# A change to a kernel

A Trainium2 kernel in raw Bass. Each change is traced through the code before it is run; then its result is given, and at the end why.

## The inputs

From the reference program:

~~~python
D_MODEL = 1024
BATCH = 1
SEQ = 256
DEPTH = 2
GRID_W = 64
HEAD_DIM = 128
ATTN_WIDTH = D_MODEL
N_HEADS = ATTN_WIDTH // HEAD_DIM
N_KV_HEADS = 2
GROUP = N_HEADS // N_KV_HEADS
KV_WIDTH = N_KV_HEADS * HEAD_DIM
Q_BLOCK = 128
ROPE_THETA = 10000.0
ROPE_HALF = HEAD_DIM // 2
POOL_WINDOWS = (2, 4, 8, 16)
N_POOL_GROUPS = 4
POOL_WIDTH = D_MODEL // 2
POOL_GROUP_DIM = POOL_WIDTH // N_POOL_GROUPS
IN_COLS = ATTN_WIDTH + 2 * KV_WIDTH + POOL_WIDTH + 2 * D_MODEL
N_PEER_HEADS = 8
PEER_QUERY_DIM = 512
SUBKEY_DIM = PEER_QUERY_DIM // 2
N_KEYS = 128
N_EXPERTS = N_KEYS * N_KEYS
PEER_TOPK = 16
TOKEN_BLOCK = 128
N_ADA = 6
EPS = 1e-6
DEPTH_2 = 4
N_MIXERS = 3
HEAD_DIM_2 = 64
ROT_DIM = HEAD_DIM_2 // 4
ROPE_THETA_2 = 500000.0
NORM_EPS = 1e-6
D_FF = 4 * D_MODEL
DIFF_HEADS = D_MODEL // (2 * HEAD_DIM_2)
DIFF_QK_WIDTH = DIFF_HEADS * 2 * HEAD_DIM_2
DIFF_V_DIM = 2 * HEAD_DIM_2
DIFF_IN = 2 * DIFF_QK_WIDTH + DIFF_HEADS * DIFF_V_DIM
DENSE_Q_BLOCK = 128
MOBA_TOPK = 3
def setup_inputs(seed=0):
    out = dict(first_inputs(seed))
    for name, value in second_inputs(seed + 1).items():
        if name != "x":
            out[name + "_2"] = value
    return out
def setup_inputs(seed=0):
    import zlib
    import numpy as np
    out = dict(_drawn_inputs(seed))
    spreads = {}
    factors = {'q_norm_w': 8.0,
     'k_norm_w': 8.0,
     'pool_scale': 2.972,
     'mlp_norm_g_2': 3.204,
     'diff_lam_q2_2': 4.059,
     'diff_subln_g_2': 3.852,
     'swa_b_in_2': 25.668,
     'swa_sinks_2': 18.377,
     'final_norm_g_2': 7.86}
    for name, (base, spread) in spreads.items():
        noise = np.random.default_rng([zlib.crc32(name.encode()), seed]).standard_normal(out[name].shape)
        drawn = base * np.exp(spread * noise) if base else spread * noise
        out[name] = __import__('jax').numpy.asarray(drawn.astype(out[name].dtype))
    for name, factor in factors.items():
        out[name] = (out[name] * factor).astype(out[name].dtype)
    return out
~~~

## The kernel

This version passes the check below. Parts that the changes do not touch are left out, as marked.

~~~python
from contextlib import ExitStack
import concourse.bass as bass
import numpy as np
from concourse import mybir
F32 = mybir.dt.float32
F32R = mybir.dt.float32r
I32 = mybir.dt.int32
U32 = mybir.dt.uint32
ALU = mybir.AluOpType
ACT = mybir.ActivationFunctionType
AX = mybir.AxisListType.X
P = 128
D = 1024
S = 256
NT = S // P
KC = D // P
UC = 512
RING = 4
RING2 = 2
NPC = 4
# ... lines 21 to 72 left out
        lo = np.clip(tok - w // 2, 0, S)
        hi = np.clip(tok + w // 2, 0, S)
        m = ((k >= lo[:, None]) & (k < hi[:, None])) / (hi - lo)[:, None].astype(np.float64) - np.eye(S)
        pools.append(m.T.reshape(NT, P, S))
    put("pool", np.stack(pools).astype(np.float32).transpose(2, 0, 1, 3))
    put("inv", np.broadcast_to((np.float32(500000.0) ** (-np.arange(0, ROT, 2, dtype=np.float32) / np.float32(ROT))).astype(np.float32), (P, 8)))
    put("iota", np.broadcast_to(np.arange(16, dtype=np.float32), (P, 16)))
    row = np.arange(P)
    put("m8", (row[:, None, None] % 8 == np.arange(8)[None, :, None]) & np.ones((1, 1, 16), bool))
    put("g16", row[:, None] // 8 == np.arange(16)[None, :])
    put("m32", np.arange(32)[None, None, :] == 8 * np.arange(4)[None, :, None] + row[:, None, None] // 16)
    return t
class Mixer:
    def __init__(self, nsub, join, width, vcol, kshare, vshare, nblk, scale, mask):
        self.nsub, self.join, self.width, self.vcol = nsub, join, width, vcol
        self.kshare, self.vshare, self.nblk, self.scale, self.mask = kshare, vshare, nblk, scale, mask
        self.nout = nsub // join
    def score_operands(self, s):
        if self.nsub == 8:
            return s, 8 + s // self.kshare, 0, 128
        c = s % 2
        return s // 2, 8 + s // self.kshare, 64 * c, 64 * c + 64
    def head_at(self, i, lag):
        d = i - self.join - lag
        return d // self.join if d >= 0 and d % self.join == 0 and d // self.join < self.nout else None
    def keys(self, t):
        return S if self.mask == "zero" else (t + 1) * P
    def blocks(self):
        return [(kt, t) for kt in range(NT) for t in range(NT) if kt * P < self.keys(t)]
    def v_at(self, o):
        c = self.vcol + self.width * (o // self.vshare)
        return c, c + self.width
GQA = Mixer(8, 1, 128, 1280, 4, 4, 10, 128.0 ** -0.5, "zero")
DIFF = Mixer(16, 2, 128, 2048, 2, 1, 16, 0.125, "causal")
MOBA = Mixer(16, 1, 64, 2048, 2, 1, 16, 0.125, "causal")
# ... lines 108 to 114 stand in the diff
        self.ring = ring
        self.unit = 0
        self.lin = 0
        self.tr = 0
        self.norm = 0
        self.xn = 0
        self.x = 0
        self.xh = 0
        self.sc = 0
        self.out = 0
        self.pn = 0
        self.slot = [0] * ring
    def next_slot(self):
        s = self.unit % self.ring
        self.unit += 1
        self.slot[s] += 1
        return s, 16 * self.slot[s]
FIRST_UNITS = ([(("ada", 4), 2), (("in", 1), 1), (("ada", 5), 3), (("in", 2), 0), (("ada", 6), 2),
                (("in", 3), 1), (("ada", 7), 3), (("in", 4), 0), (("in", 5), 1), (("ada", 8), 2), (("in", 6), 0),
                (("ada", 9), 3), (("in", 7), 1)])
# ... lines 135 to 140 stand in the diff
SUMS = [("ada", 4), ("ada", 5), ("ada", 6), ("ada", 7), ("ada", 8), ("ada", 9), ("mix", 0), ("mix", 1), ("mix", 2),
        ("ada", 10), ("ada", 11), ("mix", 3)]
SUM_AT = {u: q for q, u in enumerate(SUMS)}
def unit_table():
    at, n = {}, [0] * RING
    for u, slot in FIRST_UNITS + LATER_UNITS:
        n[slot] += 1
        at[u] = (slot, 16 * n[slot])
    return at
UNIT_AT = unit_table()
FIRST_ADA = [("ada", n) for n in range(4, 10)]
INS1 = ["x", "c", "ada_w", "ada_b", "norm_mix_w", "w_in", "q_norm_w", "k_norm_w", "w_attn_o",
        "pool_mix_w", "pool_scale", "w_pool_o", "w_out", "norm_ffn_w", "w_query", "sub_keys",
        "expert_u", "expert_v", "final_norm_w"]
INS2 = ["positions_2", "attn_norm_g_2", "mlp_norm_g_2", "diff_w_in_2", "diff_w_out_2",
        "diff_lam_q1_2", "diff_lam_k1_2", "diff_lam_q2_2", "diff_lam_k2_2", "diff_subln_g_2",
        "moba_w_in_2", "moba_w_out_2", "swa_w_in_2", "swa_b_in_2", "swa_sinks_2", "swa_w_out_2",
        "mlp_w_up_2", "mlp_w_down_2", "final_norm_g_2"]
def program(nc, T, out):
    with ExitStack() as ctx:
        def sb(name, shape, dt=F32):
            return ctx.enter_context(nc.sbuf_tensor(name, shape, dt))
        def sem(name):
            return ctx.enter_context(nc.semaphore(name))
        ctx.enter_context(nc.allow_non_contiguous_dma(reason="small parameter vectors"))
        const = sb("const", [P, CRES])
        def cst(name):
            lo, hi = COFF[name]
            return const[:, lo:hi]
        ident = cst("ident")
        x = sb("x_res", [P, NT, D])
        xn = sb("xn", [P, NT, D])
        xT_at = nc.sbuf_base
        xT = sb("xT", [P, KC, S])
        tokb_at = nc.sbuf_base
        tokb = sb("tokb", [P, NT, D])
# ... lines 177 to 273 left out
        def split_tensor(name, shape, at):
            return nc.alloc_sbuf_tensor_at(name, shape, F32R, offset=at)
# ... lines 276 to 316 left out
        tr_used = sem("transposes_copied")
# ... lines 318 to 324 left out
        qk_ready = sem("qk_ready")
# ... lines 326 to 393 left out
        cleared = [ld, sk_ld, mix_ld, [s_par, s_wide, s_poolw, x_ready, n_sq, n_rec, n_rstd,
                   xn_ready, tr_done, tr_used, lin_done, lin_used, p_tr, p_col, s_ada,
                   acc_ready, qk_ready, hn_sq, hn_rs, sc_done, sc_used, sm_max,
# ... lines 397 to 402 left out
        def wait_loop(eng, s, value, alone=False):
            eng.wait_ge(s, value)
            if alone and not isinstance(value, int):
                eng.sem_inc(waits_met, 1)
        def layer_end(eng, l):
            eng.sem_inc(arrive, 1)
# ... lines 409 to 411 left out
        def _(sp):
# ... lines 413 to 436 left out
            for l in range(DEPTH):
# ... lines 438 to 522 left out
                sp.sem_inc(go, 1)
            C = Counts(RING2)
            C.slot[0] = -1
            for i, m in enumerate(MIXERS2):
                slot = i // 3
                if m is DIFF:
# ... lines 529 to 557 left out
                with sp.Fori(0, 3) as r:
                    for k, src in enumerate((down[2 * r], up[2 * r + 2], down[2 * r + 1], up[2 * r + 3])):
                        wait_loop(sp, lo_ready, 16 * r + NPC * (u0 + k - RING2 + 1))
                        at = (u0 + k) % RING2
                        dst = ring[:, at, :, :].rearrange("p k n -> p (k n)")
                        sp.dma_start(dst.rearrange("p (k n) -> p k n", k=KC if k % 2 else 4), src).then_inc(ld[at], 16)
# ... lines 564 to 571 left out
        def _(pe):
            def tr_group(C, srcs):
                if C.tr >= 2:
                    pe.wait_ge(tr_used, C.tr - 1)
                for n, src in enumerate(srcs):
                    mm = pe.transpose(psT[:, C.tr % 2, n * P:(n + 1) * P], src, ident)
                mm.then_inc(tr_done, 1)
                C.tr += 1
# ... lines 580 to 597 left out
            def linear_by_k(C, lhs, kc, rhs, at):
# ... lines 599 to 601 left out
                for k in range(kc):
                    at(k)
# ... lines 604 to 608 left out
            def head_columns(C, b0, ready):
                pe.wait_ge(qk_ready, ready)
                for b in range(b0, b0 + 8, 2):
                    if b0:
                        pe.wait_ge(tr_used, C.tr - 3)
# ... lines 614 to 617 left out
                    C.tr += 1
            def swa_columns(C, b):
                for n in range(4):
                    blk, t = b + n // 2, n % 2
                    src = xn[:, t, (blk - 8) * P:(blk - 7) * P] if b == 8 else proj[:, t, blk * P:(blk + 1) * P]
                    mm = pe.transpose(swa_bank(b)[:, n * P:(n + 1) * P], src, ident)
                mm.then_inc(tr_done, 1)
                C.tr += 1
# ... lines 626 to 629 left out
            def first_linear(C, n, at):
# ... lines 631 to 633 left out
                for p in range(NPC):
                    at(p)
# ... lines 636 to 645 left out
            def gqa_columns(C, b, free=None):
                if free is not None:
                    pe.wait_ge(tr_used, free)
# ... lines 649 to 652 left out
                C.tr += 1
            def attention(C, m, v_piece=None, late=None, v_at=DENSE_AT):
                if v_piece is not None:
                    v_piece(0)
                pe.wait_ge(tr_used, C.tr)
                for i in range(m.nsub + 4):
                    if v_piece is not None and i in v_at:
                        v_piece(v_at[i])
                    if late is not None:
                        late(i)
                    if i < m.nsub:
                        g = C.sc + i
                        qb, kb, lo, hi = m.score_operands(i)
                        if g >= 2:
                            pe.wait_ge(sc_used, g - 1)
                        for t in range(NT):
                            n = m.keys(t)
                            mm = pe.matmul(psS[:, g % 2, t * S:t * S + n], qkT[lo:hi, qb, t * P:(t + 1) * P],
                                           qkT[lo:hi, kb, 0:n], start=True, stop=True)
                        mm.then_inc(sc_done, 1)
                    o = m.head_at(i, 2)
                    if o is not None:
                        g = C.out + o
                        pe.wait_ge(*((ex_done, C.sc + o + 1) if m.join == 1 else (pn_done, C.pn + o + 1)))
                        if g >= 2:
                            pe.wait_ge(pt_copied, g - 1)
                        for n, (kt, t) in enumerate(m.blocks()):
                            mm = pe.transpose(psT[:, g % 2, n * P:(n + 1) * P],
                                              pr[:, g % 2, t, kt * P:(kt + 1) * P], ident)
                        mm.then_inc(pt_done, 1)
                    o = m.head_at(i, 3)
                    if o is not None:
                        if v_piece is not None and o * m.width in (0, UC):
                            pe.wait_ge(lin_used, C.lin - (o == 0))
                        values(C, m, o)
                C.sc += m.nsub
                C.out += m.nout
                C.pn += m.nout if m.join == 2 else 0
            def values(C, m, o):
# ... lines 692 to 695 left out
                a, b = m.v_at(o)
# ... lines 697 to 728 left out
            with pe.Fori(0, DEPTH) as l:
# ... lines 730 to 732 left out
                C.tr = 0
                norm(C)
                def sums_in(n):
                    def at(p):
# ... lines 737 to 740 left out
                    return at
# ... lines 742 to 761 left out
                pe.wait_ge(qk_ready, 1)
# ... lines 763 to 765 left out
                for i in range(3):
                    gqa_columns(C, 2 + 2 * i, C.tr - 1 if i < 2 else None)
                pe.wait_ge(lin_used, C.lin)
                attention(C, GQA)
                pe.wait_ge(pt_copied, C.out)
                pe.wait_ge(pv_used, 4)
                tr0 = C.tr
# ... lines 773 to 777 left out
                def heads_at(k):
                    if k % 2 == 0:
                        pe.wait_ge(tr_used, tr0 + k // 2 + 1)
# ... lines 781 to 793 left out
                tr1 = C.tr
# ... lines 795 to 802 left out
                def rest_merged(k):
                    if k % 2 == 0:
                        pe.wait_ge(tr_used, tr1 + k // 2 + 1)
# ... lines 806 to 818 left out
                pe.wait_ge(tr_used, C.tr)
# ... lines 820 to 886 left out
                pe.sem_inc(v_free, NSET)
# ... lines 888 to 918 left out
            pe.wait_ge(p_col, 1)
            def row_groups(C, first, used=None):
                if used is None:
                    pe.wait_ge(x_ready, 1)
                else:
                    pe.wait_ge(lin_used, used)
                for k in range(2 * first, 2 * first + 4, 2):
                    tr_group(C, [x[:, t, (k + b) * P:(k + b + 1) * P] for b in range(2) for t in range(NT)])
            def linear2(cols, tr0=None, between=None):
                for p in range(NPC):
                    if tr0 is not None:
                        pe.wait_ge(tr_used, tr0 + p + 1)
                    linear_piece(cols, p)
                    if between is not None:
                        between(p)
            def linear_piece(cols, p):
                pair = 2 * (C.lin % 2)
                if p == 0 and C.lin >= 2:
                    pe.wait_ge(lin_used, C.lin - 1)
                pe.wait_ge(lo_ready, NPC * C.unit + p + 1)
                for t in range(NT):
                    for kk in range(2):
                        k = 2 * p + kk
                        tok = slice(t * P, (t + 1) * P)
                        w = [ws[:, p, q, kk * cols:(kk + 1) * cols] for q in range(2)]
                        mm = three(lin[:, pair + t, 0:cols], (xh[:, k, tok], xl[:, k, tok]), w,
                                   k == 0, k == KC - 1)
                mm.then_inc(pc_used, 1)
                if p == NPC - 1:
                    C.next_slot()
                    C.lin += 1
            for i, m in enumerate(MIXERS2):
                if i == 0:
                    row_groups(C, 0)
                tr0, lin0 = C.tr - 2, C.lin
                def second_half(p):
# ... lines 955 to 965 stand in the diff
                    linear2(UC)
                    pe.wait_ge(qk_ready, QK_BASE[i] + 1)
                    swa_columns(C, 8)
                    linear2(256)
# ... lines 970 to 976 stand in the diff
                        linear2(UC)
                    head_columns(C, 0, QK_BASE[i] + 1)
                    linear2(UC)
                    head_columns(C, 8, QK_BASE[i] + 2)
                    attention(C, m, lambda p: linear_piece(UC, p), v_at=SPREAD_AT if m is DIFF else DENSE_AT)
                pe.wait_ge(pt_copied, C.out)
                pe.wait_ge(pv_used, C.out)
                pe.wait_ge(tok_ready, i + 1)
                tr1 = C.tr
                def head_group(g):
                    tr_group(C, [tokb[:, t, (2 * g + b) * P:(2 * g + b + 1) * P] for b in range(2) for t in range(NT)])
                def later_heads(p):
                    if p < 2:
                        head_group(2 + p)
                head_group(0)
                head_group(1)
                linear2(UC, tr1, later_heads)
                lin1 = C.lin
                def first_half(p):
                    if p == 1:
                        row_groups(C, 0, lin1)
                linear2(UC, None, first_half)
                tr2 = C.tr - 2
                ub = i * 8
                def up(n, b, q0):
                    if not (isinstance(n, int) and n + ub < 2):
                        wait_loop(pe, rl_done, n + (ub - 1))
                    for p in range(NPC):
                        wait_loop(pe, lo_ready, q0 + (p + 1))
                        for k in range(KC):
                            w = [ws[:, p, q, k * P:(k + 1) * P] for q in range(2)]
                            mm = three((psS, psT)[b][:, p // 2, (p % 2) * S:(p % 2 + 1) * S], w,
                                       (xh[:, k, :], xl[:, k, :]), k == 0, k == KC - 1)
                        mm.then_inc(pc_used, 1)
                def first_up(q0):
                    if ub:
                        pe.wait_ge(rl_done, ub - 1)
                    for kh in range(2):
                        for p in range(NPC):
                            if kh == 0:
                                pe.wait_ge(lo_ready, q0 + p + 1)
                            if p == 0:
                                pe.wait_ge(tr_used, tr2 + 2 + 2 * kh)
# ... lines 1020 to 1068 left out
        def _(act):
# ... lines 1070 to 1092 left out
            def attention(C, m, beside=None):
                for i in range(m.nsub + 2):
                    if beside is not None:
                        beside(i)
                    if m.head_at(i, 1) is not None:
                        g = C.out + m.head_at(i, 1)
                        act.wait_ge(pt_done, g + 1)
                        if g >= 2:
                            act.wait_ge(pv_done, g - 1)
                        n = P * len(m.blocks())
                        act.activation(pT[:, g % 2, :, :].rearrange("p a s -> p (a s)")[:, 0:n], psT[:, g % 2, 0:n],
                                       ACT.Copy).then_inc(pt_copied, 1)
                    if i < m.nsub:
                        g = C.sc + i
                        act.wait_ge(*((sm_max, i + 1) if m is SWA else (sc_used, g + 1)))
                        o = C.out + i // m.join
                        if m.join == 1:
                            if o >= 2:
                                act.wait_ge(pt_done, o - 1)
                        elif i >= 4:
                            act.wait_ge(pn_done, C.pn + i // 2 - 1)
                        for t in range(NT):
                            if m.join == 1:
                                to = pr[:, g % 2, t, 0:m.keys(t)]
                            else:
                                to = pair_exp(i, t)[:, 0:m.keys(t)]
                            low = (st[:, 12 + 2 * (g % 2) + t:13 + 2 * (g % 2) + t] if m is SWA else smax[:, g % 2, t:t + 1])
                            a = act.activation(to, sm[:, g % 2, t, 0:m.keys(t)], ACT.Exp, bias=low, scale=-1.0,
                                               accum_out=esum[:, i, t:t + 1])
                        if m is SWA:
                            a = act.activation(esink[:, i, :], st[:, 12 + 2 * (g % 2):14 + 2 * (g % 2)],
                                               ACT.Exp, bias=sinks[:, i:i + 1])
                        a.then_inc(ex_done, 1)
                C.sc += m.nsub
                C.out += m.nout
                C.pn += m.nout if m.join == 2 else 0
# ... lines 1129 to 1131 left out
            with act.Fori(0, DEPTH) as l:
# ... lines 1133 to 1136 left out
                def first_high(n, p):
# ... lines 1138 to 1144 left out
                    act.activation(part(p, 0, "flat", D), raw_unit(slot)[:, p * D:(p + 1) * D], ACT.Copy).then_inc(hi_ready, 1)
# ... lines 1146 to 1181 left out
                attention(C, GQA)
                act.activation(st[:, 11:12], cst("iota")[:, 0:1], ACT.Sqrt)
                C.x += 1
                act.wait_ge(tr_used, 4 + 5 + 4 + 4)
# ... lines 1186 to 1205 left out
                act.wait_ge(tr_used, 6 * KC // 2 + 1)
# ... lines 1207 to 1245 left out
            def high_at(slot, landed, q0, kind, w, first=False, pieces=range(NPC)):
                if pieces[0] == 0:
                    wait_loop(act, *((in0_ld, 16 * DEPTH + 16) if isinstance(landed, int) and landed == 0 else (ld[slot], landed)))
                for p in pieces:
                    if not first:
                        wait_loop(act, pc_used, q0 + (p + 1 - NPC))
                    act.activation(part(p, 0, kind, w), raw_piece(slot, p, kind, w), ACT.Copy).then_inc(hi_ready, 1)
            def high(kind="flat", w=D):
                q0 = NPC * C.unit
                slot, landed = C.next_slot()
                high_at(slot, landed, q0, kind, w, first=(q0 == 0))
            def high_with_xT(C, gains, kind="flat", w=D):
                q0 = NPC * C.unit
                slot, landed = C.next_slot()
                high_at(slot, landed, q0, kind, w, first=(q0 == 0), pieces=range(0, 2))
                xT_high(C, gains, 0, 4)
                high_at(slot, landed, q0, kind, w, first=(q0 == 0), pieces=range(2, NPC))
                xT_high(C, gains, 4, KC)
            def xT_high(C, gains, k0=0, k1=KC):
                for k in range(k0, k1, 2):
                    act.wait_ge(tr_done, C.tr + 1)
                    if gains is None:
                        a = act.activation(xh[:, k:k + 2, :].rearrange("p k s -> p (k s)"), psT[:, C.tr % 2, :], ACT.Copy)
                    else:
                        for b in range(2):
                            a = act.activation(xh[:, k + b, :], psT[:, C.tr % 2, b * S:(b + 1) * S], ACT.Copy,
                                               scale=gains[:, k + b:k + b + 1])
                    a.then_inc(xh_ready, 1)
                    C.tr += 1
            for i, m in enumerate(MIXERS2):
                if m is DIFF:
                    act.wait_ge(lam_x, 3 * (i // 3) + 1)
                    act.activation(st[:, 8:10], st[:, 6:8], ACT.Exp).then_inc(lam_x, 1)
                n_in, widths = (4, [2 * cols for _, cols in SWA_UNITS]) if m is SWA else (6, [D] * 6)
                high_with_xT(C, pcol[:, 8 * i:8 * i + 8], w=widths[0])
                row_squares(C)
                row_rstd(C, i)
                def projected(n, done):
                    act.wait_ge(pc_used, done)
                    pair = 2 * (C.lin % 2)
                    for t in range(NT):
                        a = act.activation(proj[:, t, n * UC:(n + 1) * UC], lin[:, pair + t, :], ACT.Copy, scale=st[:, 4 + t:5 + t])
                    a.then_inc(lin_used, 1)
                    C.lin += 1
                C.tr += m.nblk // 2
                for n in range(1, n_in):
                    high(w=widths[n])
                    if m is not SWA:
                        projected(n - 1, NPC * (C.unit - 1))
                if m is SWA:
                    C.lin += n_in
                v_done = NPC * C.unit
                o_slot, o_landed = C.next_slot()
# ... lines 1299 to 1307 stand in the diff
                if m is DIFF:
                    act.activation(st[:, 62:63], cst("iota")[:, 1:2], ACT.Sqrt)
                    act.wait_ge(hn_sq, i // 3 + 1)
                    act.activation(st[:, 44:60], st[:, 24:40], ACT.Sqrt).then_inc(hn_rs, 1)
                xT_high(C, None if m is not DIFF else pcol[:, 64 + 8 * (i // 3):72 + 8 * (i // 3)])
                high()
                C.x += 1
                C.lin += 2
                high_with_xT(C, pcol[:, 32 + 8 * i:40 + 8 * i], "block")
                row_squares(C)
                ub = i * 8
                def relu(n, b):
                    wait_loop(act, pc_used, (2 * n - 1) * NPC + (q + NPC) if not isinstance(n, int) else q + (NPC if n == 0 else 2 * n * NPC))
                    if not (isinstance(n, int) and n + ub < 2):
                        wait_loop(act, a_done, n + (ub - 1))
                    act.activation(rl(b), (psS, psT)[b][:, :, :].rearrange("p b n -> p (b n)"), ACT.Relu).then_inc(rl_done, 1)
                def act_high(n, b):
                    wait_loop(act, sq_done, n + (ub + 1))
                    act.activation(a_s[:, b, 0, :], rl(b), ACT.Copy).then_inc(ahi_done, 1)
                q = NPC * (C.unit - 1)
                high("block")
                relu(0, 0)
                act_high(0, 0)
                s2 = C.next_slot()
                s3 = C.next_slot()
                with act.Fori(0, 3) as r:
                    for b in range(2):
                        n = 2 * r + (b + 1)
                        landed = 32 * r + 16 * b
                        q0 = 16 * r + (q + (2 + 2 * b) * NPC)
                        high_at(s2[0], landed + s2[1], q0, "flat", D)
                        relu(n, 1 - b)
                        high_at(s3[0], landed + s3[1], q0 + NPC, "block", D)
                        act_high(n, 1 - b)
                for _ in range(10):
                    C.next_slot()
# ... lines 1344 to 1347 left out
                high_at(slot, landed, q0, "flat", D, pieces=range(0, 2))
                act_high(7, 1)
                high_at(slot, landed, q0, "flat", D, pieces=range(2, NPC))
# ... lines 1351 to 1356 left out
        def _(dve):
# ... lines 1358 to 1368 left out
            def norm(C, gain_row=None):
# ... lines 1370 to 1373 left out
                dve.sem_inc(n_rec, 1)
# ... lines 1375 to 1384 left out
            def row_stats(C):
# ... lines 1386 to 1388 left out
                dve.sem_inc(n_rec, 1)
                C.norm += 1
            def tr_copy(C, dst, scale=None, shift=None, bank=None):
                dve.wait_ge(tr_done, C.tr + 1)
                for b in range(2):
                    src = (psT[:, C.tr % 2, :] if bank is None else bank)[:, b * S:(b + 1) * S]
# ... lines 1395 to 1400 left out
                ins.then_inc(tr_used, 1)
                C.tr += 1
# ... lines 1403 to 1407 left out
            def residual_unit(C, gates, n):
# ... lines 1409 to 1417 left out
                if n == 1:
                    dve.wait_ge(lin_used, C.lin)
                    dve.sem_inc(x_ready, 1)
                    C.x += 1
            def low_at(slot, q0, kind, w, pieces=range(NPC)):
                for p in pieces:
# ... lines 1424 to 1426 left out
            def low(C, kind="flat", w=D):
# ... lines 1428 to 1430 left out
            def residual_half(C, n, ready, row_scale=None):
# ... lines 1432 to 1442 left out
                if n == 1:
                    dve.wait_ge(lin_used, C.lin)
                    dve.sem_inc(x_ready, 1)
                    C.x += 1
            def low_with_xT(C, gains, second_half, early, kind="flat", w=D):
# ... lines 1448 to 1456 left out
            def xT_low(C, gains, k0=0, k1=KC):
                for k in range(k0, k1, 2):
                    C.xh += 1
                    dve.wait_ge(xh_ready, C.xh)
                    if gains is None:
                        ins = dve.tensor_tensor(xl[:, k:k + 2, :].rearrange("p k s -> p (k s)"), psT[:, C.tr % 2, :],
                                                xh[:, k:k + 2, :].rearrange("p k s -> p (k s)").bitcast(F32), ALU.subtract)
                    else:
                        for b in range(2):
                            ins = dve.scalar_tensor_tensor(out=xl[:, k + b, :], in0=psT[:, C.tr % 2, b * S:(b + 1) * S],
                                                           scalar=gains[:, k + b:k + b + 1], in1=xh[:, k + b, :].bitcast(F32),
                                                           op0=ALU.mult, op1=ALU.subtract)
                    ins.then_inc(tr_used, 1)
                    C.tr += 1
# ... lines 1471 to 1475 left out
            def swa_columns(C, m, b):
                tr_copy(C, lambda c: qkT[:, b + c, :], None if b == 8 else (lambda c: m.scale), bank=swa_bank(b))
            def attention(C, m, after=None, beside=None):
                for i in range(m.nsub + 4):
                    if beside is not None:
                        beside(i)
                    if i < m.nsub:
                        g = C.sc + i
                        dve.wait_ge(sc_done, g + 1)
                        if g >= 2:
                            dve.wait_ge(ex_done, g - 1)
                        for t in range(NT):
                            n = m.keys(t)
                            mask = cst(m.mask)[:, t * S:t * S + n]
                            ins = dve.tensor_tensor_reduce(sm[:, g % 2, t, 0:n], psS[:, g % 2, t * S:t * S + n], mask, -1.0, 3e38,
                                                           ALU.add, ALU.min, smax[:, g % 2, t:t + 1])
                        if m is SWA:
                            ins.then_inc(sc_used, 1)
                            dve.wait_ge(sc_used, g + 1)
                            ins = dve.tensor_scalar(st[:, 12 + 2 * (g % 2):14 + 2 * (g % 2)], smax[:, g % 2, :], nsink[:, i:i + 1], None, ALU.min)
                            ins.then_inc(sm_max, 1)
                        else:
                            ins.then_inc(sc_used, 1)
                    if m.join == 1 and i % 2 == 1 and 3 <= i <= m.nsub + 1:
                        shares(C, m, i - 3)
                    if m.head_at(i, 3) is not None:
                        heads(C, m, m.head_at(i, 3))
                    if m.join == 2 and i % 2 == 0 and 2 <= i <= m.nsub:
                        probs(C, m, i // 2 - 1)
                    if after is not None and i >= m.nsub:
                        after(i - m.nsub)
                C.sc += m.nsub
                C.out += m.nout
                C.pn += m.nout if m.join == 2 else 0
            def head_squares(o):
# ... lines 1511 to 1514 left out
                link(ins) if o == DIFF.nout - 1 else mark(ins)
            def heads(C, m, o):
                g = C.out + o
                if m is DIFF and o:
# ... lines 1519 to 1541 left out
            def first_low(n, p):
                slot = UNIT_AT["in", n][0] if n else 0
                dve.wait_ge(hi_ready, NPC * n + p + 1)
                dve.tensor_tensor(part(p, 1, "flat", D), raw_unit(slot)[:, p * D:(p + 1) * D], part(p, 0, "flat", D).bitcast(F32),
                                  ALU.subtract).then_inc(lo_ready, 1)
            def first_xT(C, g):
                dve.wait_ge(tr_done, C.tr + 1)
                for b in range(2):
                    k = 2 * g + b
                    ins = dve.tensor_scalar(xT_full(g)[:, b, :], psT[:, C.tr % 2, b * S:(b + 1) * S], aff[:, 0, k:k + 1],
                                            modc[:, k:k + 1], ALU.mult, ALU.add)
                ins.then_inc(tr_used, 1)
                C.tr += 1
                dve.wait_ge(tr_used, C.tr)
                dve.sem_inc(xf_ready, 1)
# ... lines 1557 to 1607 left out
            dve.sem_inc(x_done, 2)
            with dve.Fori(0, DEPTH) as l:
# ... lines 1610 to 1641 left out
                dve.sem_inc(hn_sq, 1)
# ... lines 1643 to 1645 left out
                dve.sem_inc(gate_read, 1)
                lows(5, 0)
                dve.wait_ge(hn_rs, 1)
                nh = NQ1 + NKV1
                def head_gains(t):
                    for h in range(nh):
# ... lines 1652 to 1656 left out
                def rotate(t, r):
                    v = proj[:, t, 0:nh * P].rearrange("p (h r e f) -> p h r e f", r=2, e=2, f=32)
                    w = nh * 32
                    x1, x2 = v[:, :, r, 0, :], v[:, :, r, 1, :]
                    co = cst("cos")[:, t * 64 + r * 32:t * 64 + (r + 1) * 32].rearrange("p (a f) -> p a f", a=1).to_broadcast([P, nh, 32])
                    si = cst("sin")[:, t * 64 + r * 32:t * 64 + (r + 1) * 32].rearrange("p (a f) -> p a f", a=1).to_broadcast([P, nh, 32])
# ... lines 1663 to 1679 left out
                dve.sem_inc(qk_ready, 1)
# ... lines 1681 to 1690 left out
                attention(C, GQA)
# ... lines 1692 to 1729 left out
                dve.sem_inc(u_free, GB)
# ... lines 1731 to 1739 left out
                def topk_part(h, j, t, part):
                    cb = NT * j + t
                    restart_chain()
                    if t == 0 and part == 0:
                        wait_loop(dve, ps_done, h + 1)
                        link(dve.tensor_copy(topb[:, :, 0, :], psS[:, 1, :].rearrange("p (a n) -> p a n", n=NKEY)))
                        dve.sem_inc(ps_used, 1)
# ... lines 1747 to 1776 left out
                    dve.sem_inc(idx_ready, 1)
# ... lines 1778 to 1845 left out
                    dots(PH - 1, 1, t, ahead=(t == 0), ranked=False)
                    stationaries(PH - 1, 1, t)
                restart_chain()
                link(dve.tensor_scalar(base_f[:, :], base_f[:, :], float(NEXP), None, ALU.add))
                dve.wait_ge(s_rows, 96)
                link(dve.tensor_copy(posf[:, :], posi[:, :]))
                for t in range(NT):
                    ins = dve.tensor_scalar(ang[:, 0, t, :], cst("inv"), posf[:, t:t + 1], None, ALU.mult)
                link(ins)
                TWO_PI = 2.0 * np.pi
                c1 = 6.28125
                c2 = float(np.array(np.array([TWO_PI - c1], np.float32).view(np.uint32) & np.uint32(0xFFFFF000)).view(np.float32)[0])
                c3 = float(np.float32(TWO_PI - c1 - c2))
                ROUND = 12582912.0
                for q, quarter in ((0, 0.25), (1, 0.0)):
                    a, k, r = ang[:, 0, :, :], ang[:, 1, :, :], ang[:, 4 + q, :, :]
                    link(dve.tensor_scalar(k, a, 1.0 / TWO_PI, quarter, ALU.mult, ALU.add))
                    link(dve.tensor_scalar(k, k, ROUND, None, ALU.add))
                    link(dve.tensor_scalar(k, k, -ROUND, None, ALU.add))
                    link(dve.scalar_tensor_tensor(out=r, in0=k, scalar=-c1, in1=a, op0=ALU.mult, op1=ALU.add))
                    link(dve.scalar_tensor_tensor(out=r, in0=k, scalar=-c2, in1=r, op0=ALU.mult, op1=ALU.add))
                    link(dve.scalar_tensor_tensor(out=r, in0=k, scalar=-c3, in1=r, op0=ALU.mult, op1=ALU.add))
                    if quarter:
                        link(dve.tensor_scalar(r, r, float(np.pi / 2), None, ALU.add))
                    link(dve.tensor_scalar(r, r, 3.1415925, -3.1415925, ALU.min, ALU.max))
                dve.sem_inc(rope_arg, 1)
                for t in range(NT):
                    if t == 0:
                        dve.wait_ge(v_free, NSET * 2 * PH)
                    else:
                        dve.sem_inc(arrive, 1)
                        wait_loop(dve, last_sum, l + 1)
                    for n in range(2):
                        tmp = xn[:, t, n * UC:(n + 1) * UC]
                        xs = x[:, t, n * UC:(n + 1) * UC]
                        link(dve.tensor_tensor(tmp, lin[:, 2 * n + t, :], rowb[:, 1, n * UC:(n + 1) * UC], ALU.mult))
# ... lines 1882 to 1889 stand in the diff
                    si = cs2[:, 1, t, :].rearrange("p (a f) -> p a f", a=1).to_broadcast([P, nh, 8])
                    tt = [rope_t[:, q, 0:nh * 8].rearrange("p (h f) -> p h f", f=8) for q in range(4)]
                    dve.tensor_tensor(tt[0], x1, co, ALU.mult)
                    dve.tensor_tensor(tt[1], x2, si, ALU.mult)
                    dve.tensor_tensor(tt[2], x2, co, ALU.mult)
                    link(dve.tensor_tensor(tt[3], x1, si, ALU.mult))
                    dve.tensor_tensor(x1, tt[0], tt[1], ALU.subtract)
                    link(dve.tensor_tensor(x2, tt[2], tt[3], ALU.add))
            C = Counts(RING2)
            C.slot[0] = -1
            restart_chain()
            dve.wait_ge(p_tr, 1)
            dve.tensor_copy(pcol[:, 0:80], psT[:, 0, 0:80]).then_inc(p_col, 1)
            dve.wait_ge(s_fin, 16)
            norm(C, (expert_gain, x))
            dve.sem_inc(x_ready, 1)
            C.xn = 0
            C.x = 1
            link(dve.tensor_scalar(nsink, sinks[:, :], -1.0, None, ALU.mult))
            dve.wait_ge(rope_cs, DEPTH)
            for i, m in enumerate(MIXERS2):
                slot = i // 3
                if m is DIFF:
                    dve.wait_ge(lam_e, 64 * (slot + 1))
                    for q in range(2):
                        link(dve.tensor_tensor_reduce(lamv[:, 2 * q, :], lamv[:, 2 * q, :], lamv[:, 2 * q + 1, :], 1.0, 0.0,
                                                      ALU.mult, ALU.add, st[:, 6 + q:7 + q]))
                    dve.sem_inc(lam_x, 1)
                    dve.wait_ge(lam_x, 3 * slot + 2)
                    link(dve.tensor_tensor(st[:, 60:61], st[:, 9:10], st[:, 8:9], ALU.subtract))
                    link(dve.tensor_scalar(st[:, 60:61], st[:, 60:61], -LAM_INIT[i], None, ALU.add))
                    dve.sem_inc(lam_x, 1)
                    gain = pcol[:, 64 + 8 * slot:72 + 8 * slot]
                    link(dve.tensor_scalar(gain, gain, 1.0 - LAM_INIT[i], None, ALU.mult))
                done = NPC * C.unit
                low_with_xT(C, pcol[:, 8 * i:8 * i + 8],
# ... lines 1926 to 1928 left out
                if m is SWA:
                    dve.wait_ge(s_late, 32)
                    dve.wait_ge(n_rstd, i + 2)
                    def projected(n, done):
# ... lines 1933 to 1939 left out
                        dve.sem_inc(lin_used, 1)
                        C.lin += 1
                    low(C, w=D)
                    projected(0, NPC * (C.unit - 1))
                    rope2(16, 2)
                    for t in range(NT):
                        k3 = proj[:, t, D:D + 2 * HD2].rearrange("p (h d) -> p h d", d=HD2)
                        d3 = xn[:, t, 0:2 * P].rearrange("p (h r d) -> p h r d", r=2, d=HD2)
                        dve.tensor_copy(d3[:, :, 0, :], k3)
                        ins = dve.tensor_copy(d3[:, :, 1, :], k3)
                    link(ins)
                    dve.sem_inc(qk_ready, 1)
                    low(C, w=UC)
                    projected(1, NPC * (C.unit - 1))
                    rope2(0, 8)
                    dve.sem_inc(qk_ready, 1)
                    swa_columns(C, m, 8)
                    low(C, w=UC)
                    projected(2, NPC * (C.unit - 1))
                    swa_columns(C, m, 0)
                    swa_columns(C, m, 2)
                else:
                    for n in range(3):
                        low(C)
                    dve.wait_ge(lin_used, C.lin + 2)
                    rope2(0, 16)
                    dve.sem_inc(qk_ready, 1)
                    low(C)
                    head_columns(C, m, 0)
                    dve.wait_ge(lin_used, C.lin + 4)
                    rope2(16, 16)
                    dve.sem_inc(qk_ready, 1)
                    low(C)
                    head_columns(C, m, 8)
                    C.lin += 6
                q0 = NPC * C.unit
                o_slot, _ = C.next_slot()
                def after(n):
# ... lines 1978 to 1989 stand in the diff
                if m is DIFF:
                    head_squares(m.nout - 1)
                    link(dve.tensor_scalar(st[:, 24:40], st[:, 24:40], 1.0 / P, EPS, ALU.mult, ALU.add))
                    link(dve.reciprocal(st[:, 24:40], st[:, 24:40]))
                    dve.sem_inc(hn_sq, 1)
                    dve.wait_ge(hn_rs, slot + 1)
                    for t in range(NT):
                        rows = tokb[:, t, :].rearrange("p (h d) -> p h d", d=P)
                        rstd = st[:, 44 + 8 * t:52 + 8 * t].rearrange("p (h d) -> p h d", d=1).to_broadcast([P, 8, P])
                        ins = dve.tensor_tensor(rows, rows, rstd, ALU.mult)
                    link(ins)
                dve.sem_inc(tok_ready, 1)
                xT_low(C, None if m is not DIFF else pcol[:, 64 + 8 * slot:72 + 8 * slot])
                low(C)
                u = C.unit
                residual_half(C, 0, (pc_used, NPC * (u - 1)))
                low_with_xT(C, pcol[:, 32 + 8 * i:40 + 8 * i], lambda: residual_half(C, 1, (pc_used, NPC * u)), 3, "block")
                row_stats(C)
                ub = i * 8
                def square(n, b):
                    wait_loop(dve, rl_done, n + (ub + 1))
                    dve.tensor_tensor(rl(b), rl(b), rl(b), ALU.mult).then_inc(sq_done, 1)
                def act_low(n, b):
                    wait_loop(dve, ahi_done, n + (ub + 1))
                    dve.tensor_tensor(a_s[:, b, 1, :], rl(b), a_s[:, b, 0, :].bitcast(F32), ALU.subtract).then_inc(a_done, 1)
                q = NPC * (C.unit - 1)
                low(C, "block")
                square(0, 0)
                act_low(0, 0)
                s2 = C.next_slot()
                s3 = C.next_slot()
                with dve.Fori(0, 3) as r:
                    for b in range(2):
                        n = 2 * r + (b + 1)
                        q0 = 16 * r + (q + (2 + 2 * b) * NPC)
                        low_at(s2[0], q0, "flat", D)
# ... lines 2026 to 2034 left out
                low_at(s7, q0, "flat", D, range(0, 2))
                act_low(7, 1)
                low_at(s7, q0, "flat", D, range(2, NPC))
# ... lines 2038 to 2044 left out
            dve.sem_inc(xn_ready, 2)
        @block.gpsimd
        def _(pool):
            table = {"u": T["expert_u"].rearrange("l e d -> (l e) d"), "v": T["expert_v"].rearrange("l e d -> (l e) d")}
            with pool.Fori(0, DEPTH) as l:
                for n in range(8):
                    slot = UNIT_AT["in", n][0] if n else 0
                    pool.wait_ge(hi_ready, NPC * n + NPC)
                    pool.tensor_tensor(part(3, 1, "flat", D), raw_unit(slot)[:, 3 * D:4 * D], part(3, 0, "flat", D).bitcast(F32),
# ... lines 2054 to 2115 left out
~~~

## The check

Each version is built for the chip and then run in the instruction-level simulator with its race detector on. The run must end, and the outputs must be finite and agree with the reference within bounds. A version can fail by a data race, a semaphore race, a deadlock, NaN or inf, wrong values, a read of memory that it has not written, or a refusal by the build. The simulator fills memory that was never written with NaN and refuses most reads of bytes that still belong to an earlier tile. The race detector takes semaphore waits and drains, with what follows from them, as order. Queue order serves between TensorE's matmuls and transposes, except in the row-tile case below; on another engine it does not order a compute instruction's write after an earlier compute instruction's read, whatever the distance. It also counts as data races, when nothing orders them, two engines on one PSUM bank and 32-partition quadrant, reads included; two matmuls from different row tiles of one tiling mode into one bank and quadrant; and two Pool instructions in which different Q7 cores both read or both write the same 16 partitions, the cores being counted from each operand's start partition. A wait on an engine's compute instruction covers its earlier compute instructions. Most reads of SBUF or PSUM bytes last written under another tensor's name are refused, padding included.

## Change 1, to the kernel above

~~~diff
--- before.py
+++ after.py
@@ -108,7 +108,7 @@
 SWA = Mixer(16, 1, 64, 1152, 8, 8, 10, 0.125, "band")
 MIXERS2 = [DIFF, MOBA, SWA, DIFF]
 SPLIT_HEADS = (DIFF, MOBA)
-QK_BASE = [0, 2, 4, 7]
+QK_BASE = [0, 2, 4, 8]
 LAM_INIT = [0.8 - 0.6 * float(np.exp(-0.3 * i)) for i in range(DEPTH2)]
 class Counts:
     def __init__(self, ring=RING):
@@ -135,6 +135,8 @@
 LATER_UNITS = [(("o", 0), 0), (("o", 1), 1), (("w", 0), 2), (("w", 1), 3), (("ada", 10), 0), (("ada", 11), 1)]
 NMIX = 4
 DENSE_AT = {2: 1, 3: 2, 4: 3}
+SOON_AT = {1: 1, 2: 2, 3: 3}
+SWA_HIGH_AT = {13: 0, 15: 1, 16: 2, 17: 3}
 SPREAD_AT = {3: 1, 6: 2, 9: 3}
 O_HIGH_AT = {5: 0, 7: 1, 9: 2, 12: 3}
 QBASE = 5, 6
@@ -955,11 +957,16 @@
                     if p == 0:
                         row_groups(C, 2, lin0 if i else None)
                 def late_queries(i):
-                    if i == 8:
+                    if i == 6:
                         pe.wait_ge(lin_used, C.lin)
                         pe.wait_ge(qk_ready, QK_BASE[2] + 3)
                         swa_columns(C, 4)
+                    if i == 8:
+                        pe.wait_ge(tr_used, C.tr)
+                    if i == 10:
+                        pe.wait_ge(qk_ready, QK_BASE[2] + 4)
                         swa_columns(C, 6)
+                    if i == 12:
                         pe.wait_ge(tr_used, C.tr)
                 if m is SWA:
                     linear2(256, tr0, second_half)
@@ -970,7 +977,7 @@
                     pe.wait_ge(qk_ready, QK_BASE[i] + 2)
                     swa_columns(C, 0)
                     swa_columns(C, 2)
-                    attention(C, m, lambda p: linear_piece(256, p), late_queries)
+                    attention(C, m, lambda p: linear_piece(256, p), late_queries, v_at=SOON_AT)
                 else:
                     linear2(UC, tr0, second_half)
                     for n in range(1, 4):
@@ -1299,9 +1306,10 @@
                 def beside(i):
                     if i == (11 if m is DIFF else 4) and m is not SWA:
                         projected(5, v_done)
-                    if m is DIFF:
-                        if i in O_HIGH_AT:
-                            high_at(o_slot, o_landed, v_done, "flat", D, pieces=range(O_HIGH_AT[i], O_HIGH_AT[i] + 1))
+                    if m is not MOBA:
+                        at = O_HIGH_AT if m is DIFF else SWA_HIGH_AT
+                        if i in at:
+                            high_at(o_slot, o_landed, v_done, "flat", D, pieces=range(at[i], at[i] + 1))
                     elif 5 <= i < 5 + NPC:
                         high_at(o_slot, o_landed, v_done, "flat", D, pieces=range(i - 5, i - 4))
                 attention(C, m, beside)
@@ -1882,8 +1890,8 @@
                         link(dve.tensor_tensor(xs, xs, tmp, ALU.add))
                     dve.sem_inc(x_done, 1)
                 wait_loop(dve, go, l + 1)
-            def rope2(h0, nh):
-                for t in range(NT):
+            def rope2(h0, nh, tiles=range(NT)):
+                for t in tiles:
                     v = proj[:, t, h0 * HD2:(h0 + nh) * HD2].rearrange("p (h d) -> p h d", d=HD2)
                     x1, x2 = v[:, :, 0:8], v[:, :, 8:16]
                     co = cs2[:, 0, t, :].rearrange("p (a f) -> p a f", a=1).to_broadcast([P, nh, 8])
@@ -1978,12 +1986,19 @@
                     if n < 3:
                         low_at(o_slot, q0, "flat", D, range(n, n + 1 + (n == 2)))
                 def beside(n):
+                    if n in (1, 2):
+                        rope2(8, 4, range(n - 1, n))
+                    if n == 2:
+                        dve.sem_inc(qk_ready, 1)
                     if n == 5:
                         projected(3, q0)
-                        rope2(8, 8)
+                    if n == 7:
+                        swa_columns(C, m, 4)
+                    if n in (8, 9):
+                        rope2(12, 4, range(n - 8, n - 7))
+                    if n == 9:
                         dve.sem_inc(qk_ready, 1)
-                    if n == 8:
-                        swa_columns(C, m, 4)
+                    if n == 11:
                         swa_columns(C, m, 6)
                 attention(C, m, after, beside if m is SWA else None)
                 dve.wait_ge(pv_used, C.out)
~~~

### Trace

1. Hunks in order.
- `QK_BASE` last entry goes from 7 to 8 (semaphore `qk_ready`).
- `SOON_AT` and `SWA_HIGH_AT` are new.
- PE `late_queries`: blocks 4,5 are transposed at i=6, 6,7 at i=10, with `tr_used` waits at 8 and 12. This touches `proj`, `swa_bank(4)`, `swa_bank(6)`, `tr_done`, `lin_used`.
- PE SWA attention takes pieces 1 to 3 of the fourth unit at i=1,2,3.
- ACT SWA high pieces of the output unit move to i=13,15,16,17 (`ws`, `hi_ready`).
- DVE `rope2` gains `tiles`.
- DVE `beside`: rope of heads 8-11 at n=1,2; `projected(3)` at 5; copies of 4 at 7; rope of heads 12-15 at 8,9; copies of 6 at 11.

2. Count `qk_ready`. DIFF gives 2 and MOBA 2, so the SWA base is 4. SWA adds one after `rope2(16, 2)` (5), one after `rope2(0, 8)` (6), one at n=2 (7) and one at n=9 (8). PE waits for 5, 6, `QK_BASE[2] + 3` = 7 and `QK_BASE[2] + 4` = 8. The last DIFF waits for 9 and 10, and DVE supplies those. Constants and increments agree.

3. Which columns does each rope need? `late_queries` and `swa_columns` work in blocks of 128 columns, two heads of 64 each. `rope2(8, 4)` covers columns 512:768, blocks 4,5; `rope2(12, 4)` covers 768:1024, blocks 6,7. The units' widths on PE are 256, UC, 256, 256. The first is used from D upwards for K, the second feeds `rope2(0, 8)`, leaving 512:768 for the third and 768:1024 for the fourth. `SWA_UNITS` itself and the body of `projected` are left out; the widths fit no other natural order. `projected(2)` is issued before attention, so n=1 reads written columns. `projected(3)` is at n=5, before n=8.

4. Tile ranges: n=1 gives range(0,1), n=2 range(1,2), n=8 range(0,1), n=9 range(1,2). Both tiles are rotated exactly once in each case. Could the increment at n=2 precede the writes? `rope2` ends each tile with `link(dve.tensor_tensor(x2, ...))`, and the earlier `x1` write is before it on the same engine, so the wait inside `link` (definition left out, used this way throughout) covers it. The next call's write of `tt[0]` follows that link too, so its earlier readers are finished.

5. Does `projected(3)` at n=5, or the second rope at n=8,9, collide with the transposes of blocks 4,5 that PE reads at i=6? Those read `proj` 512:768; the writes go to 768:1024. K and V lie from 1024 up. The bytes are disjoint. `xn` is read only for b == 8.

6. PE trips with the new pieces. Piece 0 goes before the loop, waiting `lin_used` for the second-last pair user. Pieces 1,2,3 at i=1,2,3 make `C.lin` final at i=3. At i=4, `head_at(4, 3)` is 0 and the wait is `lin_used, C.lin - 1`, which is the third unit, evacuated before attention. At i=12, head 8 gives 8*64 = 512 = UC, and the wait is `C.lin`. The piece must be issued before i=4 for that arithmetic, and it is. All four lows of the input units precede attention on DVE, and all highs on ACT, so `lo_ready` can be met.

7. PSUM banks. `swa_bank` and `values` are left out. At i=6 PE waits `lin_used, C.lin`, hence DVE's read of the fourth unit is finished. That wait points to the last pair of `lin` as home of these transposes: C.lin enters SWA as 16, so units use pairs 0,2,0,2; heads 0-7 use pair 0. The values of heads 2, 3, 6 and 7 now run beside pending transposes. Under this layout they are in other banks. Head 8's value matmuls, at i=12, come after `late(12)`, whose `pe.wait_ge(tr_used, C.tr)` says that the copy of blocks 6,7 is done. The copy of blocks 4,5 is done by i=8, before i=10 writes again, so even a shared bank for 4 and 6 would be safe. The bank numbers cannot be read in print.

8. Score operands. Head 8 at i=8 reads `qkT` block 4. `late(8)` precedes the score matmul and waits for the copy. Head 12 at i=12 reads block 6; `late(12)` precedes it likewise. Heads 8-11 use blocks 4,5 only. Each first read has its wait.

9. Does the PE/DVE exchange cycle? PE i=6 wants DVE n=5. DVE finishes iteration 4 with sc_done of score 4 and head 0, whose values PE issued at i=4. Good. DVE n=7 wants `tr_done` from PE i=6; before that, iteration 6 wants score 6 and head 2, both issued by PE in i=6 after `late(6)`. PE i=8 wants DVE n=7, available then. PE i=10 wants `qk_ready` 8 from DVE n=9, whose iteration 8 needs score 8 and head 4 from PE i=8. PE i=12 wants DVE n=11, after iteration 10, needing score 10 and head 6 from PE i=10. Every PE edge points to an earlier DVE trip, and every DVE edge to the same or an earlier PE trip.

10. DVE and PE transposition order: PE counts 4 then 6, DVE copies 4 at n=7 then 6 at n=11. `C.tr` on both sides rises by two in all, as before; ACT's `C.tr += m.nblk // 2` adds 5 for 8,0,2,4,6. Counts agree.

11. ACT high pieces. The loop runs i=0..17, so keys 13,15,16,17 are all met and pieces 0..3 issued in order. The wait `pc_used, q0 + (p + 1 - NPC)` concerns the fourth unit, done by PE i=3. DVE `after(0)` at i=16 takes low 0, `after(1)` at 17 low 1, `after(2)` at 18 lows 2 and 3.

12. Could DVE wait for ACT while ACT waits for DVE? ACT `beside(13)` follows ACT trip 12, needing pt_done of head 10 from PE i=13. Piece 1 at ACT 15 follows the copy of head 12, from PE i=15, which needs DVE no later than 14. Piece 2 at ACT 16 follows head 13's copy, from PE i=16. Piece 3 at ACT 17 follows head 14's copy, from PE i=17, whose needs reach at most DVE trip 17. DVE 17 needs only piece 1, and DVE 18 needs piece 3, after ACT 16. ACT 16's `pv_done` of head 12 comes from PE i=16. No cycle.

13. The new `if m is not MOBA` sends DIFF to its old table, SWA to its new one, and MOBA to the `elif` with trips 5..8. Each mixer issues four pieces, so `hi_ready` totals hold. The SP load feeding the output unit depends on earlier `lo_ready` counts, not on these.

14. Same-engine DVE neighbours in attention: the rope bodies stand between a finished reduce of `sm` and the next one, and touch only `proj`, `rope_t` and `cs2`. Operands start at partition 0 in SBUF, legal for VectorE, and no new space is taken.

15. Weighing. No fault is found. The riskiest new access is the transposes of blocks 4,5 and 6,7 staying in their banks while scores, and the values of heads 2, 3, 6 and 7, proceed. It is closed at the front by `pe.wait_ge(lin_used, C.lin)` at i=6 and at the back by `pe.wait_ge(tr_used, C.tr)` at i=12, with the unseen `swa_bank` as the remaining doubt. The forecast is that the version passes; a bank conflict would be the likeliest alternative.

Verdict before the run: it passes the check (chance of passing: 84 in 100).

### Result

The version passed the check. It also gave the right result on a Trainium2 chip.

## Why change 1 passed

A near version deadlocked:

~~~text
DeadlockException: Deadlock detected!
simulate(): machine quiescent with 11 timeline(s) still parked — deadlock:
  Core 0: DVE waits for ACT, ACT waits for PE, PE waits for DVE.
  The program has branches, so an instruction said to be still to come may never run.
  Core 0: DVE is stuck at I-13133 (TensorTensor, kernel.py:1433): piece_high_ready (Sem189) is 211 and must be >= 212. ACT I-9046 (Activation, kernel.py:1259) would add 1, but comes 5 instructions after I-9037, where ACT is stuck; 99 more instructions would add to it.
[cut]
~~~

From that version to this one:

~~~diff
--- before.py
+++ after.py
@@ -137,5 +137,5 @@
 DENSE_AT = {2: 1, 3: 2, 4: 3}
 SOON_AT = {1: 1, 2: 2, 3: 3}
-SWA_HIGH_AT = {13: 0, 15: 1, 17: 2, 18: 3}
+SWA_HIGH_AT = {13: 0, 15: 1, 16: 2, 17: 3}
 SPREAD_AT = {3: 1, 6: 2, 9: 3}
 O_HIGH_AT = {5: 0, 7: 1, 9: 2, 12: 3}
~~~

ACT's loop in `attention` is `for i in range(m.nsub + 2)`. With `nsub` 16 it runs trips 0 to 17, and `beside(i)` issues the high pieces of the output unit only at trips named in `SWA_HIGH_AT`. The passing table ends at `17: 3`, so all four pieces are issued.

The near table had `17: 2, 18: 3`. Trip 18 does not exist on ACT, so piece 3 was never issued. DVE's loop has `m.nsub + 4` trips, and `after(2)` at trip 18 takes low pieces 2 and 3. The message fits. Two dense mixers of 24 units (6 input, 2 output, 16 MLP, the last partly left out) and 4 SWA input units give q0 = 4 × 52 = 208, so piece 3 needs 212, and the semaphore stood at 211.

ACT had left attention and likely stood in `xT_high`, waiting for `tr_done`. PE likely waited for `pv_used` or `tok_ready`, which DVE gives only after `after(2)`.

The deciding rule comes from the code: an entry keyed past the issuing engine's loop issues nothing, while its consumer still waits for it.

The other exchanges hold too. PE trips 6, 8, 10 and 12 need DVE's `beside` at 5, 7, 9 and 11, each served by earlier or same-numbered trips.

The trace in hindsight. The forecast was right. Step 11 decided it: "The loop runs i=0..17, so keys 13,15,16,17 are all met", and step 12 ordered pieces 2 and 3 before DVE trip 18. One false statement is in step 6: "The piece must be issued before i=4". `v_piece` runs ahead of the values within a trip, so i=4 also serves, as in `DENSE_AT = {2: 1, 3: 2, 4: 3}`. Step 7 rested on left-out `swa_bank` and `values`, and its "C.lin enters SWA as 16" is false: with the left-out `C.lin += 2` of each MLP it enters as 20, which gives the same pairs for the units. The pass settles the bank doubt for the simulator's detector, and the chip run gave the right result.

To carry over. When work is keyed to loop trips by a table, check each key against the trip range of the engine that issues it, here `m.nsub + 2` on ACT against `m.nsub + 4` on DVE, and then that each piece is issued before its consumer's trip, or ahead of the consumer within it.
